# A change to a kernel

A Trainium2 kernel in raw Bass for eight cores. Each change is traced through the code before it is run; then its result is given, and at the end why.

## The inputs

From the reference program:

~~~python
D_MODEL = 1024
BATCH = 8
SEQ = 2048
DEPTH = 1
DEC_BATCH = 8
DEC_SEQ = 64
PAST_LEN = 4096
CHUNK = 64
Q_BLOCK = 128
H_A = 4
DK_A = 64
DV_A = 2 * DK_A
W_A = H_A * DV_A
H_B = 4
DK_B = 128
DV_B = 128
W_B = H_B * DV_B
QK_A = H_A * 2 * DK_A
QK_B = H_B * DK_B
W_IN = 2 * QK_A + 2 * W_A + 2 * QK_B + 2 * W_B + 2 * D_MODEL
EPS = 1e-6
def setup_inputs(seed: int = 0) -> dict:
    key = jax.random.key(seed)
    ks = jax.random.split(key, 20)
    f32 = jnp.float32
    nrm = lambda k, shape: jax.random.normal(k, shape, f32)
    return {
        "x_prompt": nrm(ks[0], (BATCH, SEQ, D_MODEL)),
        "x_sample": nrm(ks[1], (DEC_BATCH, DEC_SEQ, D_MODEL)),
        "cache_k_diff": nrm(ks[2], (DEPTH, DEC_BATCH, PAST_LEN, H_A, 2, DK_A)),
        "cache_v_diff": nrm(ks[3], (DEPTH, DEC_BATCH, PAST_LEN, H_A, DV_A)),
        "state_ret": nrm(ks[4], (DEPTH, DEC_BATCH, H_B, DK_B, DV_B)),
        "norm_g": 1.0 + 0.02 * nrm(ks[5], (DEPTH, D_MODEL)),
        "w_in": nrm(ks[6], (DEPTH, D_MODEL, W_IN)) * D_MODEL ** -0.5,
        "b_gate": 0.01 * nrm(ks[7], (DEPTH, 2, D_MODEL)),
        "qn_g": 1.0 + 0.02 * nrm(ks[8], (DEPTH, DK_A)),
        "kn_g": 1.0 + 0.02 * nrm(ks[9], (DEPTH, DK_A)),
        "lam_q1": 0.1 * nrm(ks[10], (DEPTH, DK_A)),
        "lam_k1": 0.1 * nrm(ks[11], (DEPTH, DK_A)),
        "lam_q2": 0.1 * nrm(ks[12], (DEPTH, DK_A)),
        "lam_k2": 0.1 * nrm(ks[13], (DEPTH, DK_A)),
        "subln_g": 1.0 + 0.02 * nrm(ks[14], (DEPTH, DV_A)),
        "w_o_diff": nrm(ks[15], (DEPTH, W_A, D_MODEL)) * W_A ** -0.5,
        "w_o_ret": nrm(ks[16], (DEPTH, W_B, D_MODEL)) * W_B ** -0.5,
        "w_out": nrm(ks[17], (DEPTH, D_MODEL, D_MODEL)) * D_MODEL ** -0.5,
    }
~~~

## The kernel

This version passes the check below. Parts that the changes do not touch are left out, as marked.

~~~python
import math
from contextlib import ExitStack
import numpy as np
import concourse.bass as bass
import concourse.mybir as mybir
from concourse.bass_utils import run_bass_kernel_spmd
F32 = mybir.dt.float32
BF = mybir.dt.bfloat16
AF = mybir.ActivationFunctionType
ALU = mybir.AluOpType
AX = mybir.AxisListType
D = 1024
SEQ = 2048
NS = 64
# ... lines 15 to 22 left out
class Signals:
# ... lines 24 to 35 left out
    def up(self, name, *key, by=1):
        sem = self.sem(name)
        self.value[name] += by
        assert key not in self.at_key, key
        self.at_key[key] = (name, self.value[name])
        return sem
    def at(self, *key):
        if self.counted is None:
            return self.sem("uncounted"), 1
        name, value = self.counted[key]
        return self.sem(name), value
def blk_info(b):
# ... lines 48 to 54 stand in the diff
BLOCKS_B = list(range(9, 17))
def bias_cols():
    p = np.arange(128, dtype=np.float64)
    cols, index = [], {}
    for h in range(4):
        for m in range(-2, 16):
            index[("pp", h, m)] = len(cols)
            cols.append(SLOPES[h] * (p - 128.0 * m - 192.0))
        for j in range(32):
            index[("sp", h, j)] = len(cols)
            cols.append(SLOPES[h] * (128.0 * j + p - (PAST + 32.0)))
        index[("sd", h)] = len(cols)
        cols.append(SLOPES[h] * (p - 32.0))
    return np.stack(cols, axis=1).astype(np.float32), index
def const_tables():
    p = np.arange(128)[:, None]
    q = np.arange(128)[None, :]
    same, later = (p // 64) == (q // 64), (p // 64) > (q // 64)
# ... lines 73 to 76 left out
    for h in range(4):
        T[:, h, :] = np.where(later, NEG, np.where(same & (p > q), 2.0 * SLOPES[h] * (q - p), 0.0))
        ahead = np.where(p > q, 2.0 * (p - q) - 128.0, -128.0)
        Dm[:, h, :] = np.where(later, 0.0, np.exp(ahead * LOGG[h]))
# ... lines 81 to 86 stand in the diff
        self.nbank = {"p": 0, "f": 0, "c": 0}
    def add(self, *step):
        self.steps.append(step)
    def bank(self, kind):
        n = self.nbank[kind]
        self.nbank[kind] += 1
        return 2 + n % 4 if kind == "p" else 6 + n % 2
    def projections(self):
# ... lines 95 to 98 left out
        for b in range(3):
            self.add("proj", b, "q", self.bank("p"))
        self.add("xtr", 3, 1)
        for b in range(3):
            self.add("proj", b, "k", self.bank("p"))
        self.add("norm", 4)
        self.add("xtr", 4, 0)
        for b in range(3):
            self.add("proj", b, "v", self.bank("p"))
            self.add("qktr", b)
        for b in range(3, 17):
            if b + 2 <= 16:
                self.add("norm", b + 2)
            self.add("proj", b, "q", self.bank("p"))
            if b > 3:
                self.add("qktr", b - 1)
            self.add("proj", b, "k", self.bank("p"))
            if b + 2 <= 16:
# ... lines 117 to 136 stand in the diff
            if b:
# ... lines 138 to 239 stand in the diff
def make_plan():
    plan = Plan()
    plan.projections()
    plan.middle()
    plan.output()
    return plan.steps
def build_program():
    steps = make_plan()
    counted = None
    for _ in range(2):
        nc = bass.Bass("TRN2", target_bir_lowering=False)
        with ExitStack() as stack:
            sig = Signals(nc, stack, counted)
            bias_tab = _write_program(nc, sig, steps)
        counted = sig.at_key
    return nc, bias_tab
def _write_program(nc, sig, steps):
    bias_tab_np, BI = bias_cols()
    NBC = bias_tab_np.shape[1]
    up, at = sig.up, sig.at
    def din(name, shape):
        return nc.dram_tensor(name, list(shape), F32, kind="ExternalInput").ap()
    def dout(name, shape):
        return nc.dram_tensor(name, list(shape), F32, kind="ExternalOutput").ap()
# ... lines 264 to 299 left out
    KVQ = sb("KVQ", [128, 8192 + 16 * 520 + 8192], BF)
    OAB = sb("OAB", [128, 2 * 4 * NTOK], BF)
    TMP = sb("TMP", [128, 9216], BF)
# ... lines 303 to 336 left out
    V = KVQ[:, 8192:16512].rearrange("p (b h e) -> p b h e", b=16, h=4)
# ... lines 338 to 377 left out
    t2 = [ar2.take(384, F32) for _ in range(2)]
    tanh = ar2.take(512, F32)
    khat = ar2.take(512)
# ... lines 381 to 394 left out
    u2 = [ar2.take(512, F32) for _ in range(2)]
    yb.append(ar2.take(512, F32))
    def unit_keys(u, j):
        first = TILES[u[1]][0]
# ... lines 399 to 401 left out
    def tensor_program(e):
        emptied = {}
        passed = {}
        def need(*key):
            sem, value = at(*key)
            if passed.get(sem.name, 0) < value:
                e.wait_ge(sem, value)
                passed[sem.name] = value
# ... lines 410 to 413 left out
        def mm_tm(bk, b, Wt):
            c0, nt = blk_info(b)
# ... lines 416 to 427 left out
        def proj(b, what, bk):
            c0, nt = blk_info(b)
# ... lines 430 to 452 left out
        def scores(step, pair, pt):
# ... lines 454 to 457 left out
            if u[0] == "p":
                h = u[2]
                c0, nq = unit_keys(u, j)
                first = TILES[u[1]][0]
# ... lines 462 to 492 left out
        def values(step, pt, last):
            u, j = step
            p = ptile[pt]
            started = j == Plan.unit_steps(u)[0]
            if started:
                take(4, "out_sum", u)
                take(5, "out_sum", u)
            need("exp", u, j)
            if u[0] == "p":
                h = u[2]
                c0, nq = unit_keys(u, j)
                need("V", j)
                for c in range(2):
                    for qi in range(c0 // 128, nq // 128):
                        ins = e.matmul(banks[4 + c][:, qi * 129:(qi + 1) * 129],
                                       lhsT=p[:, c * 384 + qi * 128:c * 384 + (qi + 1) * 128], rhs=V[:, j - 1, h, 0:129],
                                       start=(started and qi == 0), stop=(last and qi == nq // 128 - 1),
                                       skip_group_check=True)
            elif u[1] < 8:
                need("vc", u[1])
                need("vc_ones")
                for h in range(4):
                    ins = e.matmul(banks[4 + h // 2][:, (h % 2) * 129:(h % 2 + 1) * 129],
                                   lhsT=p[:, h * 128:(h + 1) * 128], rhs=vc[:, j, h, 0:129],
                                   start=(started and h % 2 == 0), stop=(last and h % 2 == 1), skip_group_check=True)
            else:
                need("V", 0)
                for h in range(4):
                    ins = e.matmul(banks[4 + h // 2][:, (h % 2) * 129:(h % 2 + 1) * 129],
                                   lhsT=p[0:NS, h * 128:(h + 1) * 128], rhs=V_s[0:NS, h, 0:129], start=(h % 2 == 0),
                                   stop=(h % 2 == 1), skip_group_check=True)
            ins.then_inc(up("values_mm", "pv_mm", u, j), 1)
        def ct(g, i, bk):
# ... lines 526 to 532 left out
            ins.then_inc(up("fill_mm", "ct", g, i), 1)
        def za(b, bk):
# ... lines 535 to 538 left out
        def rq(g, h, bk):
            c0, nq = (0, NS) if g == 0 else (NS + 256 * (g - 1), 256)
# ... lines 541 to 546 left out
        def rk(b, bk):
# ... lines 548 to 550 left out
        def rv(b, bk):
# ... lines 552 to 554 left out
        def rz(b, bk):
# ... lines 556 to 558 left out
        def rt(b, bk):
# ... lines 560 to 568 left out
        def rs(b, bk):
# ... lines 570 to 577 left out
        def ru(b, bk):
# ... lines 579 to 585 left out
        def ro(b, bk):
# ... lines 587 to 599 left out
        def out_tr(bk, b, out, own):
            c0, nt = blk_info(b)
            for h in range(4):
                gated = own[0:nt, h * 128:(h + 1) * 128] if b == 0 else out[:, h, c0:c0 + 128]
                ins = e.transpose(out=banks_bf[bk][:, h * 128:h * 128 + nt], in_=gated, identity=ident[0:nt, 0:nt])
            return ins
        def rb(b, bk):
            take(bk, "obT", b)
            need("gated_b", b)
            out_tr(bk, b, obT, gate_s[1]).then_inc(up("fill_mm", "rb_mm", b), 1)
        def oa(b, bk):
# ... lines 611 to 617 stand in the diff
            need("w", "gate", fb // 2)
            cols = slice((fb % 2) * 128, (fb % 2) * 128 + 128)
            for c in range(8):
                ins = e.matmul(banks[base][:, 0:n], lhsT=Wgate[fb // 2][:, c, cols], rhs=XNT[:, c, c0:c0 + n],
                               start=(c == 0), stop=(c == 7))
            ins.then_inc(up("gate_mm", "ga_mm", fb, t), 1)
            take(base + 1, "tgb", fb, t)
            cols = slice(256 + (fb % 2) * 128, 256 + (fb % 2) * 128 + 128)
            for c in range(8):
# ... lines 627 to 632 stand in the diff
                need("w", "oab", i, fb // 4)
                for b in range(17):
                    if fb == 0 and blk_info(b)[0] < c0 + n and sum(blk_info(b)) > c0:
                        need("oaT" if i == 0 else "obT", b)
                for c in range(4):
                    ins = e.matmul(banks[base + 2 + i][:, 0:n], lhsT=Wt[fb // 4][:, c, cols], rhs=src[:, c, c0:c0 + n],
                                   start=(c == 0), stop=(c == 3))
                ins.then_inc(up("gate_mm", what + "_mm", fb, t), 1)
        def out(b, pair):
            c0, nt = blk_info(b)
            need("mT", 7, 2 if b in BLOCKS_A else 4)
            for half in range(2):
                take(2 * pair + half, "y", b, half)
                need("w", "out", half)
                for c in range(8):
                    ins = e.matmul(banks[2 * pair + half][0:nt, :], lhsT=mT[:, c, c0:c0 + nt],
# ... lines 649 to 655 stand in the diff
            if kind in do:
                do[kind](*args)
    tanh_order = [(s[0], s[1]) for s in steps if s[0] in ("za", "rz")]
    silu_key = {"za": "sza", "rz": "szb"}
    tanh_before = {tanh_order[i]: (silu_key[tanh_order[i - 1][0]], tanh_order[i - 1][1]) for i in range(1, 34)}
    exp_back = {scores_in[i]: scores_in[i - 3] for i in range(3, len(scores_in))}
    gate_order = [(s[1], s[2]) for s in steps if s[0] == "gate"]
    gate_back = {gate_order[i]: gate_order[i - 2] for i in range(2, len(gate_order))}
    out_order = [s[1] for s in steps if s[0] == "out"]
    normed_order = ["sf" if s[0] == "sf" else s[1] for s in steps
                    if s[0] == "sf" or (s[0] == "finish" and s[1][0] == "p")]
    def slot(u):
        return normed_order.index(u) % 2
    def scalar_program(e):
        state = {"sq": 0, "gate": 0}
# ... lines 671 to 684 left out
        def proj(b, what, bk):
            nt = blk_info(b)[1]
            if what == "v":
                e.wait_ge(*at("v_mm", b))
                if b >= 2:
                    e.wait_ge(*at("v_out", b - 2))
                    e.wait_ge(*at("V", b - 2))
# ... lines 692 to 715 left out
        def scores(step, pair, pt):
            u, j = step
            p = ptile[pt]
            two = psall[:, pair * 1024:(pair + 1) * 1024].rearrange("p (c n) -> p c n", c=2)
            if step in exp_back:
                e.wait_ge(*at("pv_mm", *exp_back[step]))
            e.wait_ge(*at("s_mm", u, j))
            if u[0] == "p":
                c0, nq = unit_keys(u, j)
                col = BI[("pp", u[2], TILES[u[1]][0] - j)]
                ins = e.activation(out=p[:, 0:768].rearrange("p (c n) -> p c n", c=2)[:, :, c0:nq], in_=two[:, :, c0:nq],
                                   func=AF.Exp, bias=btab[:, col:col + 1], scale=1.0)
            elif u[1] < 8:
                for h in range(4):
                    col = BI[("sp", h, 4 * u[1] + j)]
                    ins = e.activation(out=p[:, h * 128:(h + 1) * 128].rearrange("p (c n) -> p c n", c=2),
                                       in_=two[:, :, h * 64:(h + 1) * 64], func=AF.Exp, bias=btab[:, col:col + 1], scale=1.0)
            else:
                for h in range(4):
                    col = BI[("sd", h)]
                    ins = e.activation(out=p[0:NS, h * 128:(h + 1) * 128].rearrange("p (c n) -> p c n", c=2),
                                       in_=two[0:NS, :, h * 64:(h + 1) * 64], func=AF.Exp, bias=btab[0:NS, col:col + 1],
                                       scale=1.0)
            ins.then_inc(up("exp", "exp", u, j), 1)
# ... lines 740 to 746 left out
        def za(b, bk):
            gate_tanh("za", "za_mm", b, bk)
        def rz(b, bk):
            gate_tanh("rz", "rz_mm", b, bk)
        def rq(g, h, bk):
# ... lines 752 to 756 left out
            elif h == 0:
                e.wait_ge(*at("ro_mm", 2 * g - 2))
            e.activation(out=qbT[:, h, 0:nq], in_=banks[bk][:, 0:nq], func=AF.Copy).then_inc(up("qbT", "qbT", g, h), 1)
        def rv(b, bk):
# ... lines 761 to 765 left out
        def ro(b, bk):
            nt = blk_info(b)[1]
            e.wait_ge(*at("ro_mm", b))
            if b:
                e.wait_ge(*at("gated_b", b - 1))
            e.activation(out=oc[0][0:nt, :], in_=banks[bk][0:nt, 0:384], func=AF.Copy)
            e.activation(out=oc[1][0:nt, :], in_=banks[bk][0:nt, 384:512], func=AF.Copy).then_inc(up("oc", "oc", b), 1)
        def oa(b, bk):
            c0, nt = blk_info(b)
            e.wait_ge(*at("oa_mm", b))
            e.mul(out=oaT[:, :, c0:c0 + nt], in_=banks_bf[bk][:, 0:512].rearrange("p (h t) -> p h t", h=4)[:, :, 0:nt],
                  mul=gsub[:, 0:1]).then_inc(up("oaT", "oaT", b), 1)
        def gate(fb, t, half):
            n = OUT_TILES[t][1]
            i = state["gate"] % 2
# ... lines 781 to 787 stand in the diff
            e.activation(out=tga[i][:, 0:n], in_=banks[4 * half][:, 0:n], func=AF.Tanh, bias=bgh[:, fb:fb + 1],
                         scale=0.5).then_inc(up("gate", "tga", fb, t), 1)
            e.wait_ge(*at("gb_mm", fb, t))
            if (fb, t) in gate_back:
                e.wait_ge(*at("u2", *gate_back[(fb, t)]))
            e.activation(out=tgb[i][:, 0:n], in_=banks[4 * half + 1][:, 0:n], func=AF.Tanh, bias=bgh[:, 8 + fb:9 + fb],
                         scale=0.5).then_inc(up("gate", "tgb", fb, t), 1)
        do = {"norm": norm, "proj": proj, "qktr": qktr, "scores": scores, "za": za, "rz": rz, "rq": rq, "rv": rv,
              "ro": ro, "oa": oa, "gate": gate}
        e.wait_ge(*at("ssx"))
        e.activation(out=rsx[:, 17:18], in_=epscol[:, 0:1], func=AF.Ln)
        for kind, *args in steps:
            if kind in do:
                do[kind](*args)
    def vector_program(e):
        state = {"sq": 0, "gate": 0, "out": 0, "junk": None}
        for b in range(17):
            e.memset(V[:, b - 1, :, 128:129] if b else V_s[:, :, 128:129], 1.0)
# ... lines 806 to 840 left out
        def xtr(b, bk):
            c0, nt = blk_info(b)
            e.wait_ge(*at("x_tr", b))
            e.tensor_copy(out=XNT[:, :, c0:c0 + nt], in_=banks_bf[bk].rearrange("p (k t) -> p k t", k=8)[:, :, 0:nt]
                          ).then_inc(up("XNT", "XNT", b), 1)
        def proj(b, what, bk):
# ... lines 847 to 881 left out
        def silu(b, bk, own, out, th):
            c0, nt = blk_info(b)
# ... lines 884 to 887 left out
            return e.scalar_tensor_tensor(out=out[:, :, c0:c0 + 128], in0=tanh.rearrange("p (h d) -> p h d", h=4),
                                          scalar=1.0, in1=banks[bk].rearrange("p (h d) -> p h d", h=4), op0=ALU.add,
                                          op1=ALU.mult)
        def za(b, bk):
            silu(b, bk, gate_s[0], oaT, ("za_th", b)).then_inc(up("silu", "sza", b), 1)
        def rz(b, bk):
            silu(b, bk, gate_s[1], obT, ("rz_th", b)).then_inc(up("silu", "szb", b), 1)
        def rk(b, bk):
# ... lines 896 to 901 stand in the diff
                e.wait_ge(*at("k_out", 16))
            else:
                e.wait_ge(*at("ru_mm", b - 1))
# ... lines 905 to 908 left out
        def rt(b, bk):
# ... lines 910 to 916 left out
        def rs(b, bk):
# ... lines 918 to 924 left out
        def ru(b, bk):
            e.wait_ge(*at("ru_mm", b))
            if b == 0:
# ... lines 928 to 934 stand in the diff
                return
            for h in range(4):
                ins = e.scalar_tensor_tensor(out=r32[:, h, :], in0=r32[:, h, :], scalar=math.exp(128 * LOGG[h]),
# ... lines 938 to 945 left out
        def ro(b, bk):
# ... lines 947 to 957 left out
        def gated_b(b):
            c0, nt = blk_info(b)
            e.wait_ge(*at("brs", b))
            for h in range(4):
                gated = gate_s[1][0:nt, h * 128:(h + 1) * 128] if b == 0 else obT[:, h, c0:c0 + 128]
                ins = e.scalar_tensor_tensor(out=gated, in0=och[h][0:nt, :], scalar=brs[0:nt, h:h + 1], in1=gated,
                                             op0=ALU.mult, op1=ALU.mult)
            ins.then_inc(up("b_norm", "gated_b", b), 1)
        def rb(b, bk):
            c0, nt = blk_info(b)
            e.wait_ge(*at("rb_mm", b))
            e.tensor_copy(out=obT[:, :, c0:c0 + nt],
                          in_=banks_bf[bk][:, 0:512].rearrange("p (h t) -> p h t", h=4)[:, :, 0:nt]
                          ).then_inc(up("obT", "obT", b), 1)
        def ct(g, i, bk):
            e.wait_ge(*at("ct", g, i))
# ... lines 974 to 977 left out
        def squares(u, o, n, nt):
            i = slot(u)
            if state["junk"]:
                e.wait_ge(*at(*state["junk"]))
            state["junk"] = ("oss", u)
            for m in range(n):
                ins = e.scalar_tensor_tensor(out=junk[0:nt, m, :], in0=o(m), scalar=1.0, in1=o(m), op0=ALU.mult, op1=ALU.mult,
                                             accum_out=oss[0:nt, i, m:m + 1])
            ins.then_inc(up("a_norm", "oss", u), 1)
        def gated_a(u):
            i = slot(u)
            e.wait_ge(*at("ors", u))
            if u == "sf":
# ... lines 991 to 994 left out
            else:
                for m, b in enumerate(TILES[u[1]]):
                    c0 = blk_info(b)[0]
                    gated = oaT[:, u[2], c0:c0 + 128]
                    ins = e.scalar_tensor_tensor(out=gated, in0=t2[i][:, m * 128:(m + 1) * 128],
                                                 scalar=ors[:, i, m:m + 1], in1=gated, op0=ALU.mult, op1=ALU.mult)
            ins.then_inc(up("a_norm", "gated_a", u), 1)
        def finish(u):
            if u[0] == "s":
                return finish_cache(u)
            t, h = u[1], u[2]
            blks = TILES[t]
            n = len(blks)
            e.wait_ge(*at("pv_mm", u, blks[-1]))
            i = slot(u)
            if normed_order.index(u) >= 2:
                e.wait_ge(*at("gated_a", normed_order[normed_order.index(u) - 2]))
            both = psall[:, 2048:3072].rearrange("p (c x) -> p c x", c=2)[:, :, 0:n * 129].rearrange(
                "p c (n e) -> p c n e", e=129)
            e.reciprocal(out=zinv[:, :, 0:n], in_=both[:, :, :, 128]).then_inc(up("a_norm", "zinv", u), 1)
            e.wait_ge(*at("zinv", u))
            t3 = t2[i][:, 0:n * 128].rearrange("p (n e) -> p n e", e=128)
            e.scalar_tensor_tensor(out=t3, in0=both[:, 1, :, 0:128], scalar=neglam[:, 0:1],
                                   in1=zinv[:, 1, 0:n].unsqueeze(2).to_broadcast([128, n, 128]), op0=ALU.mult, op1=ALU.mult
                                   ).then_inc(up("a_norm", "t2", u), 1)
            e.wait_ge(*at("t2", u))
            for m in range(n):
# ... lines 1022 to 1029 stand in the diff
            two = psall[:, 2048:3072].rearrange("p (c x) -> p c x", c=2)[:, :, 0:258]
            total = osum.rearrange("p (c h) e -> p c (h e)", c=2)
            if g == 0:
                e.tensor_copy(out=total, in_=two).then_inc(up("a_norm", "out_sum", u), 1)
# ... lines 1034 to 1047 left out
        def sf():
# ... lines 1049 to 1053 left out
            e.wait_ge(*at("gated_a", normed_order[normed_order.index("sf") - 2]))
            squares("sf", lambda m: osum[0:NS, m, 0:128], 4, NS)
        def gate(fb, t, half):
            n = OUT_TILES[t][1]
            i = state["gate"] % 2
            state["gate"] += 1
            for m, (th, u, what) in enumerate(((tga, u1, "u1"), (tgb, u2, "u2"))):
                e.wait_ge(*at(("tga", "tgb")[m], fb, t))
                e.wait_ge(*at(what + "_mm", fb, t))
                if (fb, t) in gate_back:
                    e.wait_ge(*at("mT", *gate_back[(fb, t)]))
                e.scalar_tensor_tensor(out=u[i][:, 0:n], in0=th[i][:, 0:n], scalar=1.0,
                                       in1=banks[4 * half + 2 + m][:, 0:n], op0=ALU.add, op1=ALU.mult
                                       ).then_inc(up("u", what, fb, t), 1)
        def out(b, pair):
# ... lines 1069 to 1072 left out
            for half in range(2):
                cs = slice(half * 512, (half + 1) * 512)
                if n >= 2:
                    e.wait_ge(*at("y_out", out_order[n - 2], half))
                e.wait_ge(*at("y_mm", b, half))
                e.scalar_tensor_tensor(out=yb[(2 * n + half) % 4][0:nt, :], in0=banks[2 * pair + half][0:nt, :], scalar=0.5,
# ... lines 1079 to 1085 stand in the diff
                do[kind](*args)
    def pool_program(e):
        state = {"gate": 0}
        def load(key, dst, src):
            e.dma_start(out=dst, in_=src).then_inc(up("ld_" + "_".join(map(str, key)), *key, by=16), 16)
        def cols(c0, n=512):
            return w_in.rearrange("(kc p) n -> p kc n", p=128)[:, :, c0:c0 + n]
        def half_cols(w, i):
            return w.rearrange("(k p) n -> p k n", p=128)[:, :, i * 512:(i + 1) * 512]
        def load_cache(g):
# ... lines 1096 to 1098 left out
            for i in range(4):
                key = ("vc", g) if i == 3 else ("vc_part", g, i)
                e.dma_start(out=vc[:, i, :, 0:128], in_=src[:, i]).then_inc(up("ld_vc", *key, by=16), 16)
        load(("ident",), ident[:], c_ident)
        for i, (what, Wt) in enumerate((("q", Wq), ("k", Wk), ("v", Wv), ("z", Wz))):
            for half in range(2):
                load(("w", what, half), Wt[:, 4 * half:4 * half + 4, :], cols(512 * i)[:, 4 * half:4 * half + 4, :])
        load(("Ttab",), Ttab[:].rearrange("p h c -> p (h c)"), c_T)
        for i, (what, Wt) in enumerate((("rq", Wrq), ("rk", Wrk), ("rv", Wrv), ("rz", Wrz))):
            load(("w", what, 0), Wt, cols(2048 + 512 * i))
        def proj(b, what, bk):
# ... lines 1110 to 1112 left out
            elif what == "v":
# ... lines 1114 to 1127 left out
        def values_out(b, nt):
# ... lines 1129 to 1131 left out
            dst = V_s[0:nt, :, 0:128] if b == 0 else V[:, b - 1, :, 0:128]
            e.tensor_copy(out=dst, in_=vfb[b % 2][0:nt, :].rearrange("p (h e) -> p h e", h=4)).then_inc(up("V", "V", b), 1)
# ... lines 1134 to 1139 left out
        def inverse_root(x, y, t, what, u):
# ... lines 1141 to 1144 left out
            for i in range(3):
# ... lines 1146 to 1152 left out
                key = (what, u) if i == 2 else (what + "_y", u, i)
                e.tensor_tensor(out=y, in0=y, in1=t, op=ALU.mult).then_inc(up("newton", *key), 1)
                e.wait_ge(*at(*key))
        def row_scale_a(u, n, nt):
            i = slot(u)
            e.wait_ge(*at("oss", u))
            if normed_order.index(u) >= 2:
                e.wait_ge(*at("gated_a", normed_order[normed_order.index(u) - 2]))
            e.tensor_scalar(out=oss[0:nt, i, 0:n], in0=oss[0:nt, i, 0:n], scalar1=128 * EPS, scalar2=None, op0=ALU.add
# ... lines 1162 to 1170 stand in the diff
            nt = blk_info(b)[1]
            e.wait_ge(*at("bss", b))
            if b:
                e.wait_ge(*at("gated_b", b - 1))
# ... lines 1175 to 1181 left out
        def values(step, pt, last):
            u, j = step
            if last and u[0] == "s" and u[1] < 7:
                e.wait_ge(*at("ct", u[1], 1))
                e.wait_ge(*at("pv_mm", u, j))
                load_cache(u[1] + 1)
        def ru(b, bk):
# ... lines 1189 to 1193 left out
        def rk(b, bk):
            if b == 0:
                for last in (15, 16):
                    e.wait_ge(*at("v_out", last))
                    e.wait_ge(*at("k_out", last))
                e.wait_ge(*at("r_in"))
                e.tensor_copy(out=Rb[0], in_=r32[:].rearrange("p h e -> p (h e)")).then_inc(up("Rb", "Rb", 0), 1)
        def load_gate(p):
            e.dma_start(out=Wgate[p][:, :, 0:256], in_=cols(4096 + 256 * p, 256)
                        ).then_inc(up("ld_gate%d" % p, "w_half", "gate", p, by=16), 16)
            e.dma_start(out=Wgate[p][:, :, 256:512], in_=cols(5120 + 256 * p, 256)
                        ).then_inc(up("ld_gate%d" % p, "w", "gate", p, by=16), 16)
        def load_gates0():
            e.wait_ge(*at("za_mm", [s[1] for s in steps if s[0] == "za"][-1]))
            load_gate(0)
        def rz(b, bk):
# ... lines 1210 to 1216 left out
        def gate(fb, t, half):
            n = OUT_TILES[t][1]
            c0 = OUT_TILES[t][0]
            i = state["gate"] % 2
# ... lines 1221 to 1227 stand in the diff
                i = 0
            e.wait_ge(*at("u1", fb, t))
# ... lines 1230 to 1236 stand in the diff
                do[kind](*args)
    def sync_program(e):
        state = {"out": 0}
        def load_x(b):
            nt = blk_info(b)[1]
            e.dma_start(out=xin[b % 4][0:nt, :], in_=rows(x_p, x_s, b)).then_inc(up("xin%d" % (b % 4), "xin", b, by=16), 16)
        def load_res(n):
            b = out_order[n]
# ... lines 1245 to 1255 left out
        for i, (dst, src) in enumerate(consts):
            key = ("consts",) if i == len(consts) - 1 else ("const", i)
            e.dma_start(out=dst, in_=src).then_inc(up("consts", *key, by=16), 16)
        tables = [(Dtab[:].rearrange("p h c -> p (h c)"), c_D), (zeta, c_zeta), (epsx, c_epsx)]
        for i, (dst, src) in enumerate(tables):
            key = ("tables",) if i == len(tables) - 1 else ("table", i)
            e.dma_start(out=dst, in_=src).then_inc(up("tables", *key, by=16), 16)
# ... lines 1263 to 1267 left out
        def proj(b, what, bk):
# ... lines 1269 to 1273 left out
            elif what == "v":
# ... lines 1275 to 1277 left out
        def ru(b, bk):
# ... lines 1279 to 1281 left out
            elif b == 16:
                e.wait_ge(*at("r32", 16))
                e.dma_start(out=r_p.rearrange("h d e -> d h e"), in_=r32[:]).then_inc(up("r_p_out", "r_p_out", by=16), 16)
        def finish(u):
            if u == ("s", 8):
                e.wait_ge(*at("s_scaled"))
                e.wait_ge(*at("ct", 7, 1))
                e.dma_start(out=shifted[0:NS, :].rearrange("p (h e) -> p h e", h=4), in_=osum[NS:128, :, 0:128]
                            ).then_inc(up("s_shifted", "s_shifted", by=16), 16)
        def gate(fb, t, half):
            if (fb, t) == gate_order[0]:
                e.wait_ge(*at("pv_mm", *last_step))
                load_res(0)
                load_res(1)
        def out(b, pair):
# ... lines 1297 to 1299 left out
            for half in range(2):
                e.wait_ge(*at("y", b, half))
                e.dma_start(out=rows(y_p, y_s, b)[:, half * 512:(half + 1) * 512], in_=yb[(2 * n + half) % 4][0:nt, :]
                            ).then_inc(up("y_out%d" % ((2 * n + half) % 4), "y_out", b, half, by=16), 16)
            if n + 2 < 17:
                load_res(n + 2)
        do = {"norm": norm, "proj": proj, "ru": ru, "finish": finish, "gate": gate, "out": out}
        for kind, *args in steps:
            if kind in do:
                do[kind](*args)
# ... lines 1310 to 1315 stand in the diff
        e.wait_ge(*at("r_p_out"))
    if sig.counted is not None:
        for name in sorted({name for name, _ in sig.counted.values()}):
            sig.sem(name)
# ... lines 1320 to 1331 left out
def kernel(x_prompt, x_sample, cache_k_diff, cache_v_diff, state_ret, norm_g, w_in, b_gate, qn_g, kn_g,
# ... lines 1333 to 1354 left out
    for b in range(8):
# ... lines 1356 to 1361 left out
        in_maps.append(m)
# ... lines 1363 to 1375 left out
~~~

## The check

Each version is built for the chip and then run in the instruction-level simulator with its race detector on. The run must end, and the outputs must be finite and agree with the reference within bounds. A version can fail by a data race, a semaphore race, a deadlock, NaN or inf, wrong values, a read of memory that it has not written, or a refusal by the build. The simulator fills memory that was never written with NaN and refuses most reads of bytes that still belong to an earlier tile.

## Change 1, to the kernel above

~~~diff
--- before.py
+++ after.py
@@ -48,7 +48,6 @@
     if b == 0:
         return 0, NS
     return NS + (b - 1) * 128, 128
-ORDER = [0, 1, 2, 3, 4, 5]
 TILES = [[1], [2, 3, 4], [5, 6, 7], [8, 9, 10], [11, 12, 13], [14, 15, 16]]
 OUT_TILES = [(0, 363), (363, 363), (726, 362), (1088, 512), (1600, 512)]
 BLOCKS_A = list(range(0, 9))
@@ -81,6 +80,18 @@
         zeta[:, h] = KSC * np.exp((127 - np.arange(128)) * LOGG[h])
         epsx[:, h] = 4.0 * EPS * np.exp(-2.0 * (np.arange(128) + 1) * LOGG[h])
     return T, Dm, zeta, epsx
+def unit_order():
+    order, g = [], 0
+    for long, short in ((5, 0), (4, 1), (3, 2)):
+        for h in range(4):
+            order.append(("p", long, h))
+            if g < 9:
+                order.append(("s", g))
+                g += 1
+            order.append(("p", short, h))
+    return order
+ROOT_US = 7.5
+BOUNDARY_US = 2.4
 class Plan:
     def __init__(self):
         self.steps = []
@@ -117,20 +128,17 @@
                 self.add("xtr", b + 2, b % 2)
             self.add("proj", b, "v", self.bank("p"))
         self.add("qktr", 16)
+    PE_US = {"za": 1.95, "rk": 1.95, "rv": 1.95, "rz": 1.95, "rq": 0.98, "ro": 0.5, "ct": 0.5}
+    ACT_US = {"za": 0.65, "rz": 0.65, "rv": 0.65, "rq": 0.45, "ro": 0.7, "oa": 0.6}
     def fill(self, kind, *args):
         self.add(kind, *args, self.bank("f"))
+        cost = self.fill_cost((kind, *args))
+        self.pe += cost
+        self.act = max(self.act, self.pe) + self.ACT_US.get(kind, 0.0)
     def middle(self):
-        units = [("p", t, h) for t in ORDER for h in range(4)]
-        cost = {u: sum(self.step_cost(u, j) for j in self.unit_steps(u)) for u in units}
-        whole = sum(cost.values())
-        order, done, g = [], 0.0, 0
-        for u in units:
-            order.append(u)
-            done += cost[u]
-            while g < 9 and done >= whole * (g + 1) / 9.6:
-                order.append(("s", g))
-                g += 1
-        seq = [(u, j) for u in order for j in self.unit_steps(u)]
+        seq = [(u, j) for u in unit_order() for j in self.unit_steps(u)]
+        whole = sum(self.step_cost(u, j) for u, j in seq)
+        entered = {}
         base = []
         for b in range(17):
             base.append(("rk", b))
@@ -138,102 +146,185 @@
                 base.append(("ro", b - 1))
             if b == 0 or b % 2:
                 base += [("rq", 0 if b == 0 else (b + 1) // 2, h) for h in range(4)]
-            base += [("rv", b), ("rt", b)]
-            if b:
-                base.append(("rb", b - 1))
-            base += [("rz", b), ("rs", b), ("ru", b)]
-        base += [("ro", 16), ("rb", 16)]
-        first = [("za", b) for b in TILES[ORDER[1]] + [0]]
-        whole_fill = sum(self.fill_cost(f) for f in base) + sum(self.fill_cost(("za", b)) for b in range(17))
-        whole = sum(self.step_cost(u, j) for u, j in seq)
-        filled, stepped = 0.0, 0.0
-        gates_out = set()
-        later = []
-        def settle(ready):
-            for item in [x for x in later if ready(x)]:
-                self.add(*item[1])
-                later.remove(item)
+            base += [("rv", b), ("rt", b), ("rz", b), ("rs", b), ("ru", b)]
+        base += [("ro", 16)]
+        gates = []
+        passed = 0.0
+        for n, (u, j) in enumerate(seq):
+            if u[0] == "p" and u[1] not in entered:
+                entered[u[1]] = n
+                gates += [(passed / whole, b) for b in TILES[u[1]]]
+            passed += self.step_cost(u, j)
+        gates.append((0.55, 0))
+        gates.sort()
+        whole_fill = sum(self.fill_cost(f) for f in base) + 17 * self.PE_US["za"]
+        self.pe = self.act = 0.0
+        ready, later, floats, exp_done = {}, [], [], {}
+        done_a, order_a = set(), []
+        filled = stepped = 0.0
+        heads_left = {t: 4 for t in range(len(TILES))}
+        def now():
+            return self.pe
+        def emit(item):
+            kind, u = item
+            later[:] = [x for x in later if x[1] != item]
+            self.add(*item)
+            if kind == "squares":
+                later.append((now() + ROOT_US, ("gated_a", u)))
+            elif kind == "gated_a":
+                done_a.add(u)
+                if u == "sf":
+                    floats.append((now() + 2.0, ("oa", 0)))
+                else:
+                    heads_left[u[1]] -= 1
+                    if heads_left[u[1]] == 0:
+                        floats.extend((now() + 2.0, ("oa", b)) for b in TILES[u[1]])
+            else:
+                floats.append((now() + 2.0, ("rb", u)))
+        def settle():
+            for due, item in sorted(later, key=lambda x: x[0]):
+                if due <= now():
+                    emit(item)
+        def settle_a(keep):
+            for u in order_a[:len(order_a) - keep]:
+                for kind in ("squares", "gated_a"):
+                    if any(x[1] == (kind, u) for x in later):
+                        emit((kind, u))
+        def settle_b(b):
+            if any(x[1] == ("gated_b", b) for x in later):
+                emit(("gated_b", b))
         def put(f):
             nonlocal filled
-            if f[0] in ("rb", "ro"):
-                settle(lambda x: x[1][0] == "gated_b")
-            elif f[0] == "oa":
-                settle(lambda x: x[1][0] == "gated_a" and (f[1] == 0) == (x[1][1] == "sf"))
-            if f[0] == "sf":
+            kind, b = f[0], f[1]
+            if kind == "sf":
+                settle_a(1)
                 self.add("sf")
-                later.append((n + 2, ("gated_a", "sf")))
+                order_a.append("sf")
+                later.append((now() + ROOT_US, ("gated_a", "sf")))
+                return
+            if kind == "ro":
+                if b:
+                    settle_b(b - 1)
+            self.fill(*f)
+            if kind in ("rk", "rt", "rs", "rv", "ru"):
+                ready[f] = now() + (3.5 if kind == "ru" else 1.7)
+            if kind == "ro":
+                later.append((now() + 2.0 + ROOT_US, ("gated_b", b)))
+            if kind == "za" and not gates:
+                self.add("load_gates0")
+            if kind not in ("oa", "rb"):
+                filled += self.fill_cost(f)
+        def after(f):
+            kind, b = f[0], f[1]
+            first = {"rt": [("rk", b)], "rs": [("rt", b)], "ru": [("rv", b)], "ro": [("rs", b), ("ru", b - 1)]}
+            return max([ready.get(x, 0.0) for x in first.get(kind, [])] + [0.0])
+        def next_gate():
+            b = gates.pop(0)[1]
+            put(("za", b))
+        def put_next():
+            settle()
+            share = stepped / whole
+            due = [x for x in floats if x[0] <= now()]
+            if due:
+                floats.remove(due[0])
+                put(due[0][1])
+            elif gates and gates[0][0] <= share + 0.04:
+                next_gate()
+            elif base and after(base[0]) <= now():
+                put(base.pop(0))
+            elif gates:
+                next_gate()
+            elif base:
+                put(base.pop(0))
             else:
-                self.fill(*f)
-            if f[0] == "ro":
-                later.append((n + 2, ("gated_b", f[1])))
-            filled += self.fill_cost(f)
-            if f[0] == "za":
-                gates_out.add(f[1])
-                if len(gates_out) == 17:
-                    self.add("load_gates0")
-        n = 0
-        for b in TILES[ORDER[0]]:
+                return False
+            return True
+        def scores(n):
+            u, j = seq[n]
+            self.add("scores", seq[n], n % 2, n % 3)
+            pe, act = self.step_parts(u, j)
+            self.pe += pe
+            self.act = max(self.act, self.pe + 0.2) + act
+            exp_done[n] = self.act + 0.2
+        for b in TILES[seq[0][0][1]]:
+            gates.remove((0.0, b))
             put(("za", b))
-        self.add("scores", seq[0], 0, 0)
+        scores(0)
         for n, (u, j) in enumerate(seq):
-            for ahead in (2, 3):
+            for ahead, i in ((3, 0), (2, 1)):
                 if n + ahead < len(seq):
                     u2, j2 = seq[n + ahead]
-                    if u2[0] == "s" and u2[1] < 8 and j2 == 0 and ahead == 3:
-                        self.fill("ct", u2[1], 0)
-                    if u2[0] == "s" and u2[1] < 8 and j2 == 0 and ahead == 2:
-                        self.fill("ct", u2[1], 1)
+                    if u2[0] == "s" and u2[1] < 8 and j2 == 0:
+                        self.fill("ct", u2[1], i)
             if n + 1 < len(seq):
-                self.add("scores", seq[n + 1], (n + 1) % 2, (n + 1) % 3)
+                scores(n + 1)
+            steps = self.unit_steps(u)
+            begun = now()
+            new = j == steps[0] and n > 0
+            while (filled < whole_fill * stepped / whole or (new and now() < begun + BOUNDARY_US)) and put_next():
+                pass
             stepped += self.step_cost(u, j)
-            settle(lambda x: x[0] <= n)
-            while filled < whole_fill * stepped / whole and (first or base):
-                put(first.pop(0) if first else base.pop(0))
-            last = j == self.unit_steps(u)[-1]
+            settle()
+            last = j == steps[-1]
             if last and u[0] == "p":
                 for b in TILES[u[1]]:
-                    if b not in gates_out:
-                        first.remove(("za", b))
+                    if any(x[1] == b for x in gates):
+                        gates[:] = [x for x in gates if x[1] != b]
                         put(("za", b))
+            self.pe = max(self.pe, exp_done[n])
             self.add("values", (u, j), n % 3, last)
+            self.pe += self.step_parts(u, j)[0]
             if last:
+                if u[0] == "p":
+                    settle_a(1)
+                    order_a.append(u)
                 self.add("finish", u)
                 if u[0] == "p":
-                    settle(lambda x: x[1][0] == "gated_a" and x[1][1] != "sf")
-                    later.append((n + 2, ("gated_a", u)))
-                if u == ("s", 8):
-                    first += [("sf",), ("oa", 0)]
-                if u[0] == "p" and u[2] == 0 and u[1] != ORDER[-1]:
-                    first += [("za", b) for b in TILES[ORDER[ORDER.index(u[1]) + 1]] if b not in gates_out and ("za", b) not in first]
-                if u[0] == "p" and u[2] == 3:
-                    first += [("oa", b) for b in TILES[u[1]]]
-        n += 9
-        settle(lambda x: True)
-        for f in first + base:
-            put(f)
-        settle(lambda x: True)
+                    later.append((now() + 2.5, ("squares", u)))
+                elif u[1] == 8:
+                    floats.append((now() + 6.0, ("sf", 0)))
+        first_gates = [(self.gate_order()[i], i) for i in range(2)]
+        while base or floats or later or gates:
+            settle()
+            if not put_next():
+                if first_gates:
+                    (fb, t), i = first_gates.pop(0)
+                    self.add("gate_in", fb, t, i)
+                    self.pe += 3.5
+                elif later:
+                    emit(min(later, key=lambda x: x[0])[1])
+                else:
+                    put(floats.pop(0)[1])
     @staticmethod
     def unit_steps(u):
         if u[0] == "s":
             return [0] if u[1] == 8 else [0, 1, 2, 3]
         return list(range(1, TILES[u[1]][-1] + 1))
     @staticmethod
+    def step_parts(u, j):
+        if u[0] == "s":
+            return 0.26, 1.3
+        n = len(TILES[u[1]]) - max(0, j - TILES[u[1]][0])
+        return 0.13 * n, 0.26 + 0.214 * n
+    @staticmethod
     def step_cost(u, j):
-        if u[0] == "s":
-            return 1.5
-        return 0.2 + 0.0018 * (len(TILES[u[1]]) * 128 - max(0, j - TILES[u[1]][0]) * 128)
+        return max(2 * Plan.step_parts(u, j)[0], Plan.step_parts(u, j)[1])
     @staticmethod
     def fill_cost(f):
-        whole = {"za": 1.73, "rk": 1.73, "rv": 1.73, "rz": 1.73, "rq": 0.87, "ro": 0.5}
-        cost = whole.get(f[0], 0.25)
-        return cost / 2 if f[0] == "rq" and f[1] == 0 else cost
+        cost = Plan.PE_US.get(f[0], 0.27)
+        return cost / 4 if f[0] == "rq" and f[1] == 0 else cost
+    PASSES = (((3, 4), BLOCKS_B), ((0, 1, 2), BLOCKS_A))
+    def gate_order(self):
+        return [(fb, t) for tiles, _ in self.PASSES for fb in range(8) for t in tiles]
     def output(self):
+        order = self.gate_order()
         n = 0
-        for tiles, blocks in (((0, 1, 2), BLOCKS_A), ((3, 4), BLOCKS_B)):
-            for fb in range(8):
-                for t in tiles:
-                    self.add("gate", fb, t, n % 2)
-                    n += 1
+        for tiles, blocks in self.PASSES:
+            for _ in range(8 * len(tiles)):
+                self.add("gate", *order[n], n % 2)
+                n += 1
+                if n + 1 < len(order):
+                    self.add("gate_in", *order[n + 1], (n + 1) % 2)
             for b in blocks:
                 self.add("out", b, self.nbank["c"] % 4)
                 self.nbank["c"] += 1
@@ -611,7 +702,7 @@
             take(bk, "oaT", b)
             need("gated_a", "sf" if b == 0 else ("p", (b + 1) // 3, 3))
             out_tr(bk, b, oaT, gate_s[0]).then_inc(up("fill_mm", "oa_mm", b), 1)
-        def gate(fb, t, half):
+        def gate_in(fb, t, half):
             c0, n = OUT_TILES[t]
             base = 4 * half
             take(base, "tga", fb, t)
@@ -627,6 +718,9 @@
                 ins = e.matmul(banks[base + 1][:, 0:n], lhsT=Wgate[fb // 2][:, c, cols], rhs=XNT[:, c, c0:c0 + n],
                                start=(c == 0), stop=(c == 7))
             ins.then_inc(up("gate_mm", "gb_mm", fb, t), 1)
+        def gate(fb, t, half):
+            c0, n = OUT_TILES[t]
+            base = 4 * half
             cols = slice((fb % 4) * 128, (fb % 4) * 128 + 128)
             for i, (what, Wt, src) in enumerate((("u1", Woa, oaT), ("u2", Wob, obT))):
                 take(base + 2 + i, what, fb, t)
@@ -649,7 +743,7 @@
                                    rhs=Wout[:, c, half * 512:(half + 1) * 512], start=(c == 0), stop=(c == 7))
                 ins.then_inc(up("y_mm", "y_mm", b, half), 1)
         do = {"xtr": xtr, "proj": proj, "qktr": qktr, "scores": scores, "values": values, "ct": ct, "za": za, "rq": rq,
-              "rk": rk, "rv": rv, "rz": rz, "rt": rt, "rs": rs, "ru": ru, "ro": ro, "rb": rb, "oa": oa, "gate": gate,
+              "rk": rk, "rv": rv, "rz": rz, "rt": rt, "rs": rs, "ru": ru, "ro": ro, "rb": rb, "oa": oa, "gate_in": gate_in, "gate": gate,
               "out": out}
         e.wait_ge(*at("ident"))
         for kind, *args in steps:
@@ -781,7 +875,7 @@
             state["gate"] += 1
             if state["gate"] == 1:
                 e.wait_ge(*at("obT", 16))
-                e.wait_ge(*at("gated_a", ("p", ORDER[-1], 3)))
+                e.wait_ge(*at("gated_a", normed_order[-1]))
             e.wait_ge(*at("ga_mm", fb, t))
             if (fb, t) in gate_back:
                 e.wait_ge(*at("u1", *gate_back[(fb, t)]))
@@ -896,6 +990,7 @@
             nt = blk_info(b)[1]
             e.wait_ge(*at("rk_mm", b))
             if b == 0:
+                e.wait_ge(*at("V", 16))
                 e.wait_ge(*at("v_out", 15))
                 e.wait_ge(*at("v_out", 16))
                 e.wait_ge(*at("k_out", 15))
@@ -928,7 +1023,7 @@
                 e.wait_ge(*at("Rb", 0))
             elif b == 1:
                 e.wait_ge(*at("r_s_out"))
-            elif b > 2:
+            elif b >= 2:
                 e.wait_ge(*at("Rb", b))
             if b == 1:
                 e.tensor_copy(out=r32[:].rearrange("p h e -> p (h e)"), in_=banks[bk]).then_inc(up("r32", "r32", b), 1)
@@ -1022,8 +1117,10 @@
                 ins = e.scalar_tensor_tensor(out=t3[:, m, :], in0=both[:, 0, m, 0:128], scalar=zinv[:, 0, m:m + 1],
                                              in1=t3[:, m, :], op0=ALU.mult, op1=ALU.add)
             ins.then_inc(up("a_norm", "out_sum", u), 1)
+        def squares_of(u):
+            i, n = slot(u), len(TILES[u[1]])
             e.wait_ge(*at("out_sum", u))
-            squares(u, lambda m: t3[:, m, :], n, 128)
+            squares(u, lambda m: t2[i][:, m * 128:(m + 1) * 128], n, 128)
         def finish_cache(u):
             g = u[1]
             e.wait_ge(*at("pv_mm", u, Plan.unit_steps(u)[-1]))
@@ -1079,7 +1176,7 @@
                                        in1=xres[n % 2][0:nt, cs], op0=ALU.mult, op1=ALU.add
                                        ).then_inc(up("y", "y", b, half), 1)
         do = {"norm": norm, "xtr": xtr, "proj": proj, "qktr": qktr, "za": za, "rz": rz, "rk": rk, "rt": rt, "rs": rs,
-              "ru": ru, "ro": ro, "rb": rb, "ct": ct, "finish": finish, "sf": sf, "gated_a": gated_a,
+              "ru": ru, "ro": ro, "rb": rb, "ct": ct, "finish": finish, "squares": squares_of, "sf": sf, "gated_a": gated_a,
               "gated_b": gated_b, "gate": gate, "out": out}
         for kind, *args in steps:
             if kind in do:
@@ -1162,9 +1259,8 @@
                             ).then_inc(up("newton", "oss_eps", u), 1)
             e.wait_ge(*at("oss_eps", u))
             inverse_root(oss[0:nt, i, 0:n], ors[0:nt, i, 0:n], nwt[0:nt, 0, 0:n], "ors", u)
-        def finish(u):
-            if u[0] == "p":
-                row_scale_a(u, len(TILES[u[1]]), 128)
+        def squares(u):
+            row_scale_a(u, len(TILES[u[1]]), 128)
         def sf():
             row_scale_a("sf", 4, NS)
         def ro(b, bk):
@@ -1221,7 +1317,7 @@
             state["gate"] += 1
             if state["gate"] == 1:
                 e.wait_ge(*at("ro_mm", 16))
-                e.wait_ge(*at("gated_a", ("p", ORDER[-1], 3)))
+                e.wait_ge(*at("gated_a", normed_order[-1]))
                 e.wait_ge(*at("obT", 16))
                 for i in range(2):
                     load(("w", "out", i), Wout[:, :, i * 512:(i + 1) * 512], half_cols(w_out, i))
@@ -1230,7 +1326,7 @@
             e.wait_ge(*at("u2", fb, t))
             e.tensor_tensor(out=mT[:, fb, c0:c0 + n], in0=u1[i][:, 0:n], in1=u2[i][:, 0:n], op=ALU.add
                             ).then_inc(up("mT", "mT", fb, t), 1)
-        do = {"proj": proj, "values": values, "rk": rk, "ru": ru, "finish": finish, "sf": sf, "ro": ro, "load_gates0": load_gates0,
+        do = {"proj": proj, "values": values, "rk": rk, "ru": ru, "squares": squares, "sf": sf, "ro": ro, "load_gates0": load_gates0,
               "rz": rz, "gate": gate}
         for kind, *args in steps:
             if kind in do:
@@ -1310,6 +1406,7 @@
         for b in (15, 16):
             e.wait_ge(*at("v_out", b))
             e.wait_ge(*at("k_out", b))
+        for b in out_order[-2:]:
             for half in range(2):
                 e.wait_ge(*at("y_out", b, half))
         e.wait_ge(*at("r_s_out"))
~~~

### Trace

1. Hunks, in diff order.
   - `ORDER` is dropped. `unit_order()`, `ROOT_US` and `BOUNDARY_US` are added.
   - `Plan.middle` is rewritten: order of za, base fills, rb, oa, squares, gated_a, gated_b; f banks 6 and 7.
   - `gate_order`, `PASSES` and `output`: tiles 3,4 go first, and `gate_in` is a separate step.
   - Tensor: `gate` is split into `gate_in` (banks 4*half, +1) and `gate` (banks +2, +3).
   - Scalar and Pool first gate wait on `normed_order[-1]`.
   - Vector: rk(0) waits `V` 16, ru(2) waits `Rb` 2, and `squares_of` leaves `finish`.
   - Pool: `finish` becomes `squares`.
   - Sync: the final waits use `out_order[-2:]`.

2. Unit order. The list runs p5h0, s0, p0h0, p5h1, s1, p0h1, and so on; s8 falls after p3h0. All 24 p units and 9 s units occur once, and s0..s8 stay ascending, which the osum accumulation needs. The bias column for t=5 has m = 14-j, from 13 to -2, inside `range(-2, 16)`. For p0, `unit_steps` gives [1], so started and last are both true and `start` clears banks 4 and 5 once each. Closed.

3. ct placement. s0 begins at n=16. At n=13 ct(0,0) is added, at n=14 ct(0,1), and scores(16) is issued in iteration 15. Between s0 and s1 stand 1+16 steps, so `load_cache(1)`, issued at s0's last `values`, precedes ct(1,0) in step order. s8 gets no ct, as before. Closed.

4. Gates. With step costs 13.79 (p5), 0.474 (p0), 11.08, 2.97, 8.38, 5.67 and 5.2 per cache unit, `whole` is about 212. Tile entry shares are 0, 0.09, 0.37, 0.44, 0.73, 0.77, plus 0.55 for block 0. `gates.remove((0.0, b))` finds 14, 15, 16, since `passed` is 0.0 at n=0. Does za(0) precede gated_a("sf")? s8 stands near share 0.77, and `put_next` takes a due gate before base, so za(0) is emitted from about 0.51. For p units, the loop before the last `values` forces missing za steps. `load_gates0` is added only when `gates` is empty after a za, which happens once. Its Pool wait is on the last za, already earlier in the list. Closed.

5. Slots and `squares`. `finish(u)` waits `gated_a` of index idx-2. Does that step stand earlier? `settle_a(1)` runs before `order_a.append(u)` and emits squares, then gated_a, for all but the last entry, so idx-2 is emitted. The same holds for "sf" in `put`; `order_a` and `normed_order` list the same things in the same order. For a p unit, `emit("squares")` appends gated_a to `later`, and the inner loop over kinds then finds it. No wait names a later step.

6. Buffers of the split. `squares_of` waits `out_sum` of u and reads `t2[i]`, written by finish(u). The next writer of that slot, idx+2, waits gated_a(idx), which waits ors(u), which waits oss(u). oss and ors rewrites for idx+2 sit behind the same wait. `junk` is guarded by `state["junk"]`, a wait on the last oss or bss wherever the step now falls.

7. zinv. The old `finish` ended with a wait on `out_sum`; the new one does not. Can the next finish overwrite zinv while the last multiply reads it? The next finish first waits `pv_mm` of its own unit, and the tensor queue began that unit with `take(4, "out_sum", u)`. What `take` does is left out; by its use it waits for the bank's previous key, here `out_sum` of the previous unit. The write is then ordered behind the reads through TensorE. Closed, on that reading.

8. oa and rb. Heads of one tile finish in order 0..3, and gated_a due times follow the squares order, so `("p", t, 3)` is last. oa floats only after `heads_left` is 0. rb(b) floats after gated_b(b). `put("ro", b)` calls `settle_b(b-1)`, so the scalar and Pool waits on `gated_b` b-1 look backward. rb(16) is the last rb, so the `obT` 16 wait covers the others. rz(b) precedes ro(b) in base, so gated_b finds its silu.

9. rk(0) and ru(2). `V` 16 is incremented by Pool in `values_out`, part of the projections, before any rk. `at("Rb", 2)` needs a key; Pool's ru is left out at 1189-1193. The old `b > 2` waits name Rb 3 onward, and ru(1) creates r32 for the state entering block 2, so Rb 2 is what ro(2) would read. The increment is not visible, but the pattern points to Pool's ru(1), a step earlier than ru(2). If so the wait only tightens an order: r32 is not updated until its copy is taken.

10. `gate_in` supply. The first two come from `first_gates`, popped only when `put_next` returns False. Can the tail loop end too soon? Base ends with ro(16), whose gated_b is due 9.5 us later. oa and rb floats cost 0.27 each and only a few remain, so the loop goes idle at least twice; each pop advances 3.5. Then in `output`, after gate index k, n is k+1 and `order[n + 1]` is index k+2, half (k+2)%2. k=0 gives 2 and k=37 gives 39. Each of the 40 gates gets one `gate_in`, always before it.

11. Banks of the early `gate_in`. Index 0 takes banks 0,1, last emptied by exp; index 1 takes 4,5, last emptied by `out_sum`. All `values` steps are issued before the tail. Weights: `need("w", "gate", fb // 2)`, with Wgate[0] coming from `load_gates0`. The scalar write of tga still waits `obT` 16 and the last gated_a; sf's gated_a stands far earlier, so `normed_order[-1]` covers it.

12. Pass boundary. Gates 0..15 are pass one. `gate_in` 16 and 17 are issued after gates 14 and 15, before `out` of block 9. `out` pair 0 takes bank 0, whose emptying key is tga of gate 16, a step later in the list. Deadlock? ScalarE has no `out` steps. Its gate 16 waits ga_mm (issued) and `u1` of gate 14, from VectorE's gate 14, before any `out`. So tga(16), tgb(16), tga(17) and tgb(17) run without y_mm, and banks 0, 1, 4, 5 free up. VectorE's out(9) then gets y_mm. No cycle. Gate 16 itself takes banks 2 and 3 after the y reads.

13. Output geometry. Block 9 starts at 64+8*128 = 1088, the start of tile 3; blocks 9..16 end at 2112. `need("mT", 7, 4)` for these blocks is the last sum of pass one, and `("mT", 7, 2)` the last of pass two, on Pool's own counter. `need("oaT"/"obT", b)` at fb 0 is per overlapping block, so swapped tiles stay covered. The last two of `out_order` are 7 and 8, and four halves touch all four `y_out` semaphores. `load_res` follows `out_order`.

14. PSUM rule. The Trainium skill says any two engines in one bank and quadrant at once collide; every moved matmul group still goes through `take`. Closed.

15. Weighing. No printed line yields a cycle, a stale buffer or a missing key. The riskiest access is the `out` matmul into bank 0 that waits for tga of a later gate step; it closes because ScalarE reaches `e.activation(out=tga[i]...` needing only u1 of gate 14. Remaining doubt lies in left-out lines: arena aliases, Pool's rz loads, and the Rb 2 key. The forecast is a pass.

Verdict before the run: it passes the check (chance of passing: 75 in 100).

### Result

The version passed the check.

## Why change 1 passed

A near version failed with a data race:

~~~text
RaceCondition: Single-core race (core 0)
WRITE(TMP) without proper synchronization with prior op READ(TMP) which is Pool instruction #69, but this WRITE is only synchronized with Pool instructions through #68.
Prior Instruction I-10115 :  PL TensorCopy out=[dt.bfloat16@KVQ_set+15992:[[24704, 128], [130, 4], [1, 128]]] in=[dt.float32@TMP_set+2560:[[4608, 128], [1, 512]]]  update:S[V]++1
Current Instruction I-8496 : DVE TensorTensor out=[dt.bfloat16@TMP_set+4864:[[9216, 64], [1, 512]]] in=[dt.float32@psall_set+3584:[[4096, 64], [1, 512]], dt.float32@smalls_set:[[81, 64], [1, 4], [0, 128]]] op=AluOpType.mult  update:S[khat]++1
~~~

From that version to this one:

~~~diff
--- before.py
+++ after.py
@@ -991,4 +991,5 @@
             e.wait_ge(*at("rk_mm", b))
             if b == 0:
+                e.wait_ge(*at("V", 16))
                 e.wait_ge(*at("v_out", 15))
                 e.wait_ge(*at("v_out", 16))
@@ -1023,5 +1024,5 @@
             elif b == 1:
                 e.wait_ge(*at("r_s_out"))
-            elif b > 2:
+            elif b >= 2:
                 e.wait_ge(*at("Rb", b))
             if b == 1:
@@ -1406,4 +1407,5 @@
             e.wait_ge(*at("v_out", b))
             e.wait_ge(*at("k_out", b))
+        for b in out_order[-2:]:
             for half in range(2):
                 e.wait_ge(*at("y_out", b, half))
~~~

The riskiest place is VectorE's `rk(0)`, which writes `khat`. The near version's message gives that write as 64 partitions of `TMP_set+4864` in bf16, bytes 9728 to 10752. Pool's I-10115 reads fp32 elements 2560 to 3072 of the same buffer, bytes 10240 to 12288, so 512 bytes overlap. Its output offset 15992 is 8192 + 15*520, which is `V` of block 16.

The near version's `rk(0)` waits on `v_out` and `k_out`. Those order DMAs, not Pool's copy, so Pool instruction #69 was unordered with the write. The added `e.wait_ge(*at("V", 16))` waits on the count that I-10115 itself raises. The rule comes from the message: a write to bytes that another engine reads needs synchronization that reaches that reader, here Pool instructions through #69.

The earlier kernel lacked this wait. There `gated_a` of the first one-step unit likely protected it. It waits `ors`, which Pool raises after its `V` copies, and was placed one step on; `rk(0)` came only after eight `za` fills: the one put and the four queued at the start, and three more appended when the first unit of tile 1 ended, before `first` was empty. Now the first unit has 16 steps, so `rk(0)` can come before any `ors` wait. Overlap on the chip: not run.

The trace in hindsight. Step 9 met the deciding line but recorded only that `V` 16 is "incremented by Pool". It never asked which bytes `khat` shares with that copy's input, so the real hazard was not closed; step 15 named the `out` matmul instead. The recounted figures hold: 13.79 and 212 in step 4, 40 gates in step 10, 1088 in step 13. Step 7 rested on the left-out `take`, step 9 on a left-out `Rb` increment, and step 10 on time estimates. The pass settles that the `Rb` 2 key exists, that the arena aliases are ordered on this schedule and that no cycle arises.

To carry over. When a reordered schedule moves a write into reused scratch earlier, list every engine that still reads the old bytes and check for a wait on each. A wait on the DMA that reads them does not cover a Pool copy of the same bytes when the DMA was issued without a wait for that copy.
